# A change to a kernel

A Trainium2 kernel in Tile. Each change is traced through the code before it is run; then its result is given, and at the end why.

## The inputs

From the reference program:

~~~python
D_MODEL = 1024
BATCH = 1
SEQ = 512
DEPTH = 1
GRID_W = 64
CTX_LEN = 256
MIX_W = D_MODEL
GDN_W = MIX_W // 2
GDN_DK = 128
GDN_DV = 128
GDN_HEADS = GDN_W // GDN_DV
SSM_W = MIX_W - GDN_W
SSM_HEADDIM = 64
SSM_HEADS = SSM_W // SSM_HEADDIM
SSM_GROUPS = 2
SSM_STATE = 128
SHORT_CONV = 3
CHUNK = 64
D_FF = ((8 * D_MODEL // 3 + 127) // 128) * 128
FFN_CONV = 3
EPS = 1e-6
GDN_SPLITS = (GDN_HEADS * GDN_DK, GDN_HEADS * GDN_DK, GDN_HEADS * GDN_DV, GDN_W, 2 * GDN_HEADS, 2 * GDN_HEADS)
SSM_SPLITS = (SSM_W, SSM_W, SSM_GROUPS * SSM_STATE, SSM_GROUPS * SSM_STATE, 2 * SSM_HEADS)
IN_DIM = sum(GDN_SPLITS) + sum(SSM_SPLITS)
GDN_CONV_CH = 2 * GDN_HEADS * GDN_DK + GDN_HEADS * GDN_DV
SSM_CONV_CH = SSM_W + 2 * SSM_GROUPS * SSM_STATE
DEPTH_2 = 2
Q_BLOCK = 128
N_A = DEPTH_2 // 2
N_B = DEPTH_2 - N_A
ALPHA = (2.0 * DEPTH_2) ** 0.25
BETA = (8.0 * DEPTH_2) ** -0.25
A_HEAD_DIM = 64
A_HEADS = D_MODEL // A_HEAD_DIM
LORA_W = 64
LORA_A = 64
LORA_G = 128
def setup_inputs(seed=0):
    out = dict(first_inputs(seed))
    for name, value in second_inputs(seed + 1).items():
        if name != "x":
            out[name + "_2"] = value
    return out
def setup_inputs(seed=0):
    import zlib
    import numpy as np
    out = dict(_drawn_inputs(seed))
    spreads = {}
    factors = {'ctx': 3.745,
     'c_ctx': 5.155,
     'b_ada': 3.844,
     'norm1_g': 2.746,
     'gdn_norm_g': 6.624,
     'ssm_conv_b': 7.277,
     'ssm_D': 35.432,
     'ssm_norm_g': 4.793,
     'norm2_g': 3.63,
     'ffn_conv_b': 8.0,
     'a_w1_2': 8.0,
     'a_w2_2': 8.0,
     'a_a0_2': 7.003,
     'a_k_k_2': 19.452,
     'a_k_a_2': 5.488,
     'a_lnx_g_2': 5.904,
     'a_lnx_b_2': 8.0,
     'b_subln_g_2': 5.179}
    for name, (base, spread) in spreads.items():
        noise = np.random.default_rng([zlib.crc32(name.encode()), seed]).standard_normal(out[name].shape)
        drawn = base * np.exp(spread * noise) if base else spread * noise
        out[name] = jnp.asarray(drawn.astype(out[name].dtype))
    for name, factor in factors.items():
        out[name] = (out[name] * factor).astype(out[name].dtype)
    return out
~~~

## The kernel

This version passes the check below. Parts that the changes do not touch are left out, as marked.

~~~python
import math
from contextlib import contextmanager
import numpy as np
import concourse.bass as bass
from concourse import mybir
F32 = mybir.dt.float32
F32R = mybir.dt.float32r
AF = mybir.ActivationFunctionType
ALU = mybir.AluOpType
AX = mybir.AxisListType
PSUM = bass.MemoryType.PSUM
DRAM = bass.MemoryType.DRAM
L = 512
LC = 256
# ... lines 15 to 18 left out
EXP_M05 = math.exp(-0.5)
HALF = (slice(0, 64), slice(64, 128))
# ... lines 21 to 74 left out
def _pack(i):
# ... lines 76 to 116 left out
    vec = {
# ... lines 118 to 125 left out
        "mu": _cm(i["a_mu_2"][0]), "w0": _cm(i["a_w0_2"][0]), "a0": _cm(i["a_a0_2"][0]),
        "k_k": _cm(i["a_k_k_2"][0]), "k_a": _cm(i["a_k_a_2"][0]), "r_k": _cm(i["a_r_k_2"][0].reshape(-1)),
        "lxg": _cm(i["a_lnx_g_2"][0]), "lxb": _cm(i["a_lnx_b_2"][0]),
# ... lines 129 to 133 left out
def weave(*streams):
    done, parked = {}, []
    heap = [(0.0, i, g) for i, g in enumerate(streams)]
    while heap:
        heap.sort(key=lambda e: e[:2])
        t, i, g = heap.pop(0)
        try:
            y = next(g)
        except StopIteration:
            continue
        if isinstance(y, str):
            done[y] = t
            heap.append((t, i, g))
            back = [e for e in parked if all(n in done for n in e[3])]
            parked = [e for e in parked if e not in back]
            heap += [(max([e[0]] + [done[n] for n in e[3]]), e[1], e[2]) for e in back]
        elif isinstance(y, tuple):
            if all(n in done for n in y):
                heap.append((max([t] + [done[n] for n in y]), i, g))
            else:
                parked.append((t, i, g, y))
# ... lines 155 to 160 stand in the diff
        self.tc, self.nc, self.a, self.out = tc, tc.nc, a, out
        self.coff, self.voff, self.dbg, self.stop = coff, voff, dbg or {}, stop
        self.n = 0
        self.cost = dict.fromkeys(("pe", "dve", "act"), 0.0)
    @contextmanager
    def phase(self, banks=None, **bufs):
        self.n += 1
        kw = {"bufs": 1, "reuse_waits": "tile"}
        with self.tc.tile_pool(name=f"phase{self.n}", **kw) as p:
            self.pools.append((p, bufs))
            if banks:
                assert sum(banks.values()) <= 8
                with self.tc.tile_pool(name=f"banks{self.n}", space=PSUM, **kw) as self.ps:
                    self.banks = banks
                    yield
            else:
                yield
            self.pools.pop()
    def tile(self, tag, shape=(128, L), dt=F32):
        self.n += 1
        pool, bufs = next((p, b[tag]) for p, b in reversed(self.pools) if tag in b)
        return pool.tile(list(shape), dt, tag=tag, name=f"{tag}_{self.n}", bufs=bufs)
    def keep(self, name, shape, dt=F32):
        self.n += 1
        return self.pk.tile(list(shape), dt, tag=name, name=f"{name}_{self.n}", bufs=1)
    def scratch(self, name, shape, bufs=1):
        self.n += 1
        return self.pd.tile(list(shape), F32, tag=name, name=f"{name}_{self.n}", bufs=bufs)
    def bank(self, tag="mm"):
        self.n += 1
        return self.ps.tile([128, 512], F32, tag=tag, name=f"{tag}_{self.n}", bufs=self.banks[tag])
    def C(self, k, lo=0, hi=None):
        o, w = self.coff[k]
        return self.cst[:, o + lo:o + (w if hi is None else hi)]
    def V(self, k, lo=0, n=None):
        o, w = self.voff[k]
        return self.vec[:, o + lo:o + (w if n is None else lo + n)]
# ... lines 198 to 200 left out
    def spend(self, engine, out, least, rate):
        n = 1
        for k in out.shape[1:]:
            n *= k
        self.cost[engine] += least + n / rate
    def mm(self, out, l, r, **kw):
        full = l.dtype == F32R and r.shape[-1] >= 256
        self.spend("pe", out, 0.0, 2400.0 if full else 600.0 if l.shape[-1] > 64 else 790.0)
        self.nc.tensor.matmul(out, l, r, **kw)
# ... lines 210 to 212 left out
    def act(self, out, in_, f=AF.Identity, **kw):
        self.spend("act", out, 0.2, 1400.0)
        self.nc.scalar.activation(out, in_, f, **kw)
    def round(self, out, in_):
        self.spend("act", out, 0.2, 1400.0)
        self.nc.scalar.copy(out, in_)
    def copy(self, out, in_):
        self.spend("dve", out, 0.06, 960.0)
        self.nc.vector.tensor_copy(out, in_)
    def tt(self, out, a, b, op):
        self.spend("dve", out, 0.06, 960.0)
        self.nc.vector.tensor_tensor(out, a, b, op=op)
    def stt(self, out, a, s, b, op0, op1):
        self.spend("dve", out, 0.06, 960.0)
        self.nc.vector.scalar_tensor_tensor(out, a, s, b, op0, op1)
    def ts(self, out, a, s1, op0, s2=None, op1=None):
        self.spend("dve", out, 0.06, 960.0)
        if op1 is None:
            self.nc.vector.tensor_scalar(out, a, s1, None, op0)
        else:
            self.nc.vector.tensor_scalar(out, a, s1, s2, op0, op1)
    def recip(self, out, in_):
        self.nc.vector.reciprocal(out, in_)
    def unit(self, src, kt=8, view=None):
        nc = self.nc
        raw = self.tile("wr", (128, 1024))
        hi, lo = self.tile("wh", (128, 1024), F32R), self.tile("wl", (128, 1024), F32R)
        n = kt * 128
        nc.sync.dma_start(raw[:, :n], src.rearrange("p k m -> p (k m)"))
        self.round(hi[:, :n], raw[:, :n])
        self.tt(lo[:, :n], raw[:, :n], hi[:, :n].bitcast(F32), ALU.subtract)
        m = view or 128
        return hi.rearrange("p (k m) -> p k m", m=m), lo.rearrange("p (k m) -> p k m", m=m)
    def split(self, src, tag, n=L):
        hi, lo = self.tile(tag, (128, n), F32R), self.tile(tag, (128, n), F32R)
        self.round(hi, src)
        self.tt(lo, src, hi.bitcast(F32), ALU.subtract)
        return hi, lo
    def mm3(self, ps, wh, wl, ah, al, first, last):
        mm = self.mm
        mm(ps, wh, ah, start=first, stop=False)
        mm(ps, wh, al, start=False, stop=False)
        mm(ps, wl, ah, start=False, stop=last)
    def gemm(self, ps, w, acts, kt=8):
        hi, lo = w
        for k in range(kt):
            self.mm3(ps, hi[:, k, :], lo[:, k, :], acts[k][0], acts[k][1], k == 0, k == kt - 1)
    def add_square(self, acc, x, first, n=L):
# ... lines 261 to 263 left out
            s = self.tile("se", (128, n))
# ... lines 265 to 267 left out
        ps = self.bank("l2")
# ... lines 269 to 271 left out
        self.act(r, r, AF.Exp, scale=-0.5)
        return r
    def modulated(self, x, rstd, gs, sh, hi, lo, n=L):
        t = self.tile("ct", (128, n))
        self.stt(t, x, gs, rstd, ALU.mult, ALU.mult)
        self.act(hi, t, bias=sh)
# ... lines 278 to 280 left out
        e = self.tile("se", (128, n))
        self.act(e, x, AF.Exp, scale=-1.0)
        self.sigmoid_tail(e)
        self.tt(out, x, e, ALU.mult)
    def sigmoid_tail(self, e):
        self.ts(e, e, 1.0, ALU.add, 1e19, ALU.min)
        self.act(e, e, AF.Ln)
        self.act(e, e, AF.Exp, scale=-1.0)
# ... lines 289 to 361 left out
        rc = self.rstd_of(sc, LC)
# ... lines 363 to 377 left out
                w = self.tile("wl", (128, 1024))
# ... lines 379 to 417 left out
        self.S, self.mix = {}, []
# ... lines 419 to 424 left out
        order = [("small", 0)]
# ... lines 426 to 429 left out
        for nm, i in order:
# ... lines 431 to 440 left out
        tag, bk = (("sA", "pA"), ("hx", "mm"))[h0]
# ... lines 442 to 453 left out
    def project(self, nm, i):
        w = self.unit(self.a["w_in"][self.COLS[nm] + i])
        for which, acts, n in (("c", self.hc, LC), ("x", self.hx, L)):
# ... lines 457 to 464 left out
                o = self.tile("ct")
# ... lines 466 to 469 left out
            else:
                if which == "c":
                    if i % 2 == 0:
                        self.pair[nm, i // 2] = self.tile("x", (128, 2, LC))
# ... lines 474 to 476 left out
                t = self.tile("ct", (128, n))
# ... lines 478 to 498 left out
        ps = self.bank("l2")[:, :n]
        self.mm(ps, self.C("ones"), t, start=True, stop=True)
        self.act(t, ps, AF.Ln, bias=self.C("val", 0, 1))
        self.act(t, t, AF.Exp, scale=-0.5)
        self.stt(o, o, scale, t, ALU.mult, ALU.mult)
    def row_scalars(self, which, n):
# ... lines 505 to 507 left out
        t, sp, val, gcum = (self.tile("sA", (64, n)) for _ in range(4))
# ... lines 509 to 513 left out
        self.act(t, t, AF.Ln, bias=1.0)
# ... lines 515 to 529 left out
        for off, cs in ((0, 64), (64, 128)):
            for d in range(2):
                g = gcum[32 * d:32 * d + 32].rearrange("p (c i) -> p c i", i=cs)
                last = g[:, :, cs - 1:cs] if d == 0 else g[:, :, 0:1]
# ... lines 534 to 537 left out
        tk = self.tile("AB", (128, nb, 2, 128))
# ... lines 539 to 549 left out
        gb, ke, kd, sb, xd = (self.keep(nm + which, (128, 2, h, nb)) for nm, h in
                              (("gbias", 4), ("kesc", 4), ("kdsc", 4), ("sbias", 8), ("xsc", 8)))
        for d in range(2):
            self.tt(gb[:, d], v[:, 0, 1, d, 4:8], v[:, 0, 0, d, 0:4], ALU.subtract)
            self.tt(kd[:, d], v[:, 0, 1, d, 4:8], v[:, 1, 0, d, 0:4], ALU.add)
            self.tt(sb[:, d], v[:, 0, 1, d, 8:16], v[:, 0, 0, d, 8:16], ALU.subtract)
            self.tt(xd[:, d], v[:, 0, 1, d, 8:16], v[:, 1, 1, d, 8:16], ALU.add)
            self.act(ke[:, d], v[:, 0, 0, d, 0:4], AF.Exp)
        self.act(kd, kd, AF.Exp)
        self.act(xd, xd, AF.Exp)
        self.rows[which] = {"rh": rh, "gb": gb, "ke": ke, "kd": kd, "sb": sb, "xd": xd}
# ... lines 561 to 565 left out
    def inverse(self, src, masks, dirs, tag, bk, out=None):
        nc = self.nc
        nb = 8
        flat = lambda a: a.rearrange("p b i -> p (b i)")
        def mask(k):
            return self.C(k).unsqueeze(1).to_broadcast([128, nb, 64])
        D, off = (self.tile(tag, (128, nb, 64)) for _ in range(2))
        self.tt(D, src, mask(masks[0]), ALU.mult)
        comp, U16, pr = (self.tile("small", (128, nb, 16)) for _ in range(3))
        nc.vector.tensor_reduce(comp, D.rearrange("p b (r i) -> p b i r", r=4), AX.X, ALU.add)
        AB = self.broadcast_rows(flat(comp))
        self.copy(U16, self.C("d16").unsqueeze(1).to_broadcast([128, nb, 16]))
        self.tt(off, src, mask(masks[1]), ALU.mult)
        yield 5.0
        for j in range(15):
            yield 0.4
            for lo, hi, d in dirs:
                jj = j if d == 0 else 15 - j
                a, z = (jj + 1, 16) if d == 0 else (0, jj)
                u, o = U16[:, lo:hi, a:z], pr[:, lo:hi, a:z]
                self.tt(o, AB(jj)[:, lo:hi, a:z], U16[:, lo:hi, jj:jj + 1].to_broadcast([128, hi - lo, z - a]), ALU.mult)
                self.tt(u, u, o, ALU.subtract)
        T = self.tile(tag, (128, nb, 64))
        self.tt(D.rearrange("p b (r i) -> p b r i", r=4), U16.unsqueeze(2).to_broadcast([128, nb, 4, 16]),
                self.C("m16").rearrange("p (r i) -> p r i", r=4).unsqueeze(1).to_broadcast([128, nb, 4, 16]), ALU.mult)
        nc.vector.transpose(flat(T), flat(D))
        yield 1.5
        def prod(l, r):
            ps = self.bank(bk)
            for b in range(nb):
                for s in HALF:
                    w = l(b, s)
                    k = s if w.shape[0] == 64 else slice(0, 128)
                    self.mm(ps[s, b * 64:(b + 1) * 64], w, r[k, b, :], start=True, stop=True)
            return ps.rearrange("p (b i) -> p b i", i=64)
        ps = prod(lambda b, s: off[s, b], T)
        FT = [self.tile(tag, (128, 4, 2, 64)) for _ in range(2)]
        for i, f in enumerate(FT):
            for h, s in enumerate(HALF):
                nc.gpsimd.memset(f[HALF[1 - h], :, h], 0.0)
                self.act(f[s, :, h], ps[s, 4 * i:4 * i + 4], AF.Copy)
        yield 2.0
        W = D
        for step in range(3):
            ps = prod(lambda b, s: FT[b // 4][:, b % 4, HALF.index(s)], W)
            if step == 2 and out:
                for i, o in enumerate(out):
                    bs = slice(4 * i, 4 * i + 4)
                    for s in HALF:
                        self.tt(o[s, :, s], D[s, bs], ps[s, bs], ALU.add)
            else:
                W = (off, T, off)[step]
                self.tt(W, D, ps, ALU.add)
            yield 2.0
        return W
    def broadcast_rows(self, comp):
        nc = self.nc
        sd = self.scratch("invs", (128, 128), bufs=6)
        nc.sync.dma_start(sd, comp)
        AB = [self.tile("AB", (128, 8, 128)) for _ in range(2)]
# ... lines 626 to 629 left out
    def gdn_prep(self, which, heads, tag, bk):
# ... lines 631 to 637 left out
        R = self.rows[which]
        mm, ident = self.mm, self.C("ident")
# ... lines 640 to 668 left out
            g1 = self.tile("st", (128, 8))
# ... lines 670 to 695 left out
        def scaled(nm, d):
# ... lines 697 to 701 left out
        for d in range(2):
            pw, pu = self.bank(bk), self.bank(bk)
# ... lines 704 to 717 left out
    def gdn_chain(self, which, heads, tag, bk):
        nc, S = self.nc, self.S
        x, h0 = which == "x", heads[0]
        nbh = 4 // len(heads)
        mm = self.mm
# ... lines 723 to 725 left out
        for step in range(nch):
            for i, h in enumerate(heads):
                for d in range(2):
# ... lines 729 to 731 left out
                    W, Q = HALF[c], HALF[1 - c]
# ... lines 733 to 741 left out
                        vn = self.tile("vn", (128, 128))
# ... lines 743 to 748 left out
                        s1 = self.tile("S", (128, 128))
# ... lines 750 to 767 left out
        ms = self.tile("st", (128, 4))
        for b in range(4):
            sq = self.tile("vn", (128, 128))
            self.act(sq, o[:, b], AF.Square, accum_out=ms[:, b:b + 1])
        self.act(ms, ms, AF.Ln, scale=1.0 / 128, bias=self.C("val", 0, 1))
        self.act(ms, ms, AF.Exp, scale=-0.5)
        for b in range(4):
            self.act(o[:, b], o[:, b], AF.Copy, scale=ms[:, b:b + 1])
        ps = self.bank("l2")
        for b in range(4):
            self.tr(ps[:, b * 128:(b + 1) * 128], o[:, b, :], self.C("ident"))
        z = self.tile("ct")
# ... lines 780 to 786 left out
        R = self.rows[which]
        mm, ident = self.mm, self.C("ident")
        if x:
            xtok = [t[:, i] for t in (self.tile("wr", (128, 2, 512)) for _ in range(2)) for i in range(2)]
            bt = self.tile("wl", (128, 2, 2, 2, 128))
            btok = [bt[:, 0], bt[:, 1]]
            hs = [t[:, i] for t in (self.tile(w, (128, 2, 512)) for w in ("wh", "wh", "wl")) for i in range(2)]
# ... lines 794 to 847 left out
    def ssd_out(self, H):
        nc = self.nc
        R = self.rows["x"]
        mm = self.mm
# ... lines 852 to 861 left out
        acc, self.Y = self.tile("acc"), []
        for t in range(4):
# ... lines 864 to 872 left out
                    e = self.tile("se", (128, 4, 128))
# ... lines 874 to 885 left out
            for d in range(2):
                pe = self.bank("l2")
                r = 32 * d + 8 + 2 * t
                sp = self.tile("vn", (128, 2, 64), F32R)
# ... lines 890 to 893 left out
                po = self.bank("l2")
# ... lines 895 to 899 left out
            z = self.tile("ct")
# ... lines 901 to 907 left out
        ps = self.bank("l2")
        self.mm(ps, self.C("ones"), self.yacc, start=True, stop=True)
        r = self.tile("lt")
        self.act(r, ps, AF.Ln, scale=1.0 / 512, bias=self.C("val", 0, 1))
        self.act(r, r, AF.Exp, scale=-0.5)
# ... lines 913 to 935 left out
    def conv_glu(self):
# ... lines 937 to 942 left out
        for f0, nf in ((0, 8), (8, 8), (16, 6)):
            hid = []
            for f in range(f0, f0 + nf):
# ... lines 946 to 948 left out
                t = self.tile("ct")
# ... lines 950 to 952 left out
                pu = self.bank()
# ... lines 954 to 969 left out
    def conv2d(self, t, ps, f):
        tv = t.rearrange("p (y x) -> p y x", x=64)
        pv = ps.rearrange("p (y x) -> p y x", x=64)
        w = lambda dy, dx: self.V("fcw", 22 * (3 * (dy + 1) + dx + 1) + f, 1)
        self.act(t, ps, AF.Identity, scale=w(0, 0), bias=self.V("fcb", f, 1))
        for dy in (-1, 0, 1):
            for dx in (-1, 0, 1):
                if dy or dx:
                    y0, y1, x0, x1 = max(0, -dy), 8 - max(0, dy), max(0, -dx), 64 - max(0, dx)
                    o = tv[:, y0:y1, x0:x1]
                    self.stt(o, pv[:, y0 + dy:y1 + dy, x0 + dx:x1 + dx], w(dy, dx), o, ALU.mult, ALU.add)
    def add_stats(self, m, x):
        if m == 0:
            self.s1, self.acc = self.tile("s1"), self.tile("acc")
            self.copy(self.s1, x)
# ... lines 985 to 987 left out
    def layer_norm(self, l):
        mm, ones = self.mm, self.C("ones")
        p1, p2 = self.bank("l2"), self.bank("l2")
        mm(p1, ones, self.s1, start=True, stop=True)
        mm(p2, ones, self.acc, start=True, stop=True)
        mean, r, sq = (self.tile("lt") for _ in range(3))
        self.act(mean, p1, AF.Copy, scale=1.0 / 1024)
        self.act(sq, p1, AF.Square, scale=1.0 / 1024)
        self.stt(r, p2, 1.0 / 1024, sq, ALU.mult, ALU.subtract)
        self.ts(r, r, 0.0, ALU.max)
        self.act(r, r, AF.Ln, bias=self.C("val", 1, 2))
        self.act(r, r, AF.Exp, scale=-0.5)
        self.tt(mean, mean, r, ALU.mult)
        for k in range(8):
            x = self.x[k]
            self.tt(x, x, r, ALU.mult)
            self.tt(x, x, mean, ALU.subtract)
            self.act(x, x, AF.Identity, scale=self.V("lng", 8 * l + k, 1), bias=self.V("lnb", 8 * l + k, 1))
    def rwkv(self):
        self.rc = self.keep("rc", (128, 24))
# ... lines 1008 to 1150 stand in the diff
            ps = self.bank()
            self.gemm(ps, u, acts)
            x = self.x[m]
            if xd is not None:
                x = self.tile("ct")
                self.nc.scalar.dma_start(x, xd[m])
# ... lines 1157 to 1288 stand in the diff
    def mlp_body(self, l):
        acts = [self.split(self.x[k], "a") for k in range(8)]
        for g in range(4):
            hid = []
            for f in range(8 * g, 8 * g + 8):
                w = self.unit(self.a["w_m1"][l, f])
                ps = self.bank()
                self.gemm(ps, w, acts)
                t = self.tile("ct")
                self.act(t, ps, AF.Relu)
                hi, lo = self.tile("h", dt=F32R), self.tile("h", dt=F32R)
                self.act(hi, t, AF.Square)
                self.tt(t, t, t, ALU.mult)
                self.tt(lo, t, hi.bitcast(F32), ALU.subtract)
                hid.append((hi, lo))
            for m in range(8):
                w = self.unit(self.a["w_m2"][l, m, :, 8 * g:8 * g + 8, :])
                ps = self.bank()
                self.gemm(ps, w, hid)
                self.stt(self.x[m], self.x[m], ALPHA if g == 0 else 1.0, ps, ALU.mult, ALU.add)
# ... lines 1309 to 1319 left out
    def attention(self):
        with self.phase({"mm": 2, "pv": 2, "l2": 2, "at": 2}, a=16, vt=8, kq=6, e=6, aT=3, AB=1, w2=2, ct=3, se=3, lt=3):
            self.attention_body()
    def attention_body(self):
        nc = self.nc
        mm, ident = self.mm, self.C("ident")
        bt = self.tile("AB", (32, 2, 640))
# ... lines 1327 to 1341 left out
        spill = self.scratch("spx2", (8, 128, 512))
# ... lines 1343 to 1349 left out
            tmp = self.tile("ct")
# ... lines 1351 to 1357 left out
        outs = []
        for t in range(8):
            if t % 4 == 0:
                bias = self.tile("AB", (128, 4, 512))
# ... lines 1362 to 1372 left out
        outs = [self.split(o, "a") for o in outs]
# ... lines 1374 to 1379 left out
        l = self.tile("w2", (128, 256))
        d = self.a["lam"]
        nc.scalar.dma_start(l, bass.AP(tensor=d.tensor, offset=d.offset, ap=[[0, 128], [1, 256]]))
        p = self.tile("w2", (128, 2, 64))
        lv = l.rearrange("p (a b i) -> p a b i", a=2, b=2)
        self.tt(p, lv[:, :, 0, :], lv[:, :, 1, :], ALU.mult)
        s = self.tile("st", (128, 2))
# ... lines 1387 to 1391 left out
    def attend(self, t, k, q, bias, vt, nlam, g1):
        nc = self.nc
        mm, ident = self.mm, self.C("ident")
        po = self.bank("pv")
        for b in range(4):
            n = 128 * (b + 1)
            p, w = [], []
            for s in HALF:
# ... lines 1400 to 1402 left out
                st = self.tile("st", (128, 4))
# ... lines 1404 to 1420 left out
        ms = self.tile("st", (128, 4))
        for b in range(4):
            sq = self.tile("vn", (128, 128))
            self.act(sq, pv[:, b], AF.Square, accum_out=ms[:, b:b + 1])
        self.act(ms, ms, AF.Ln, scale=1.0 / 128, bias=self.C("val", 1, 2))
        self.act(ms, ms, AF.Exp, scale=-0.5)
        y = self.tile("ct", (128, 4, 128))
        self.tt(y, pv, ms.unsqueeze(2).to_broadcast([128, 4, 128]), ALU.mult)
        ps = self.bank("at")
# ... lines 1430 to 1432 left out
        self.act(o, ps, AF.Copy, scale=g1)
# ... lines 1434 to 1446 left out
~~~

## The check

Each version is built for the chip and then run in the instruction-level simulator with its race detector on. The run must end, and the outputs must be finite and agree with the reference within bounds. A version can fail by a data race, a semaphore race, a deadlock, NaN or inf, wrong values, a read of memory that it has not written, or a refusal by the build. The simulator fills memory that was never written with NaN and refuses most reads of bytes that still belong to an earlier tile. Tile gives a tile its slot at its first write; tiles of one tag take their slots in the order in which the code first writes them, while other ready work may be reordered; a deadlock over slots is found when the kernel is built.

## Change 1, to the kernel above

~~~diff
--- before.py
+++ after.py
@@ -155,6 +155,41 @@
         else:
             heap.append((t + y, i, g))
     assert not parked, [e[3] for e in parked]
+def schedule(cost, *streams):
+    done, parked = set(), []
+    clock = dict.fromkeys(cost, 0.0)
+    live = [(0.0, i, g) for i, g in enumerate(streams)]
+    while live:
+        now = clock["pe"]
+        late = [e for e in live if e[0] <= now]
+        e = min(late, key=lambda e: (e[1] == 0, e[0], e[1])) if late else min(live, key=lambda e: e[:2])
+        live.remove(e)
+        t, i, g = e
+        start = max(now, t)
+        before = dict(cost)
+        try:
+            y = next(g)
+        except StopIteration:
+            y = None
+        end = start
+        for k in cost:
+            if cost[k] > before[k]:
+                clock[k] = max(clock[k], start) + cost[k] - before[k]
+                end = max(end, clock[k])
+        if isinstance(y, str):
+            done.add(y)
+            back = [e for e in parked if all(n in done for n in e[3])]
+            parked = [e for e in parked if e not in back]
+            live += [(max(e[0], end), e[1], e[2]) for e in back]
+            live.append((end, i, g))
+        elif isinstance(y, tuple):
+            if all(n in done for n in y):
+                live.append((end, i, g))
+            else:
+                parked.append((end, i, g, y))
+        elif y is not None:
+            live.append((end + y, i, g))
+    assert not parked, [e[3] for e in parked]
 class Net:
     PERM = {"x": 8, "acc": 1, "s1": 1, "wr": 2, "wl": 2, "wh": 2, "small": 6, "vn": 4, "st": 10}
     def __init__(self, tc, a, out, coff, voff, dbg=None, stop=None):
@@ -1008,143 +1043,243 @@
         self.ts(self.rc[:, 0:8], self.V("w0"), -1.0, ALU.mult)
         self.ts(self.rc[:, 8:16], self.V("a0"), -1.0, ALU.mult)
         self.ts(self.rc[:, 16:24], self.V("k_a"), -1.0, ALU.mult, 1.0, ALU.add)
-        self.spill = {nm: self.scratch("sp" + nm, (8, 128, 512)) for nm in ("x", "k", "v", "kk", "kp", "pc", "rate")}
-        with self.phase(xr=8, gh=2):
-            with self.phase({"mm": 3, "l2": 1, "lo": 3, "la": 1}, xx=8, b=32, l=6, lh=2, w2=6, cm=1, ct=3, se=2, sp=6):
-                self.time_projections()
-            with self.phase({"mm": 2, "r0": 2, "r1": 2, "r2": 2}, r0=9, r1=9, r2=9, R0=4, R1=4, R2=4, AB=2, w2=6, rr=4):
+        self.xd = self.scratch("spx", (8, 128, 512))
+        with self.phase(xk=8, xs=16, gh=2, lh=2):
+            with self.phase({"mm": 2}, lw=8, ls=2, xx=3, l=8, ct=1, se=2):
+                self.token_shifts()
+            with self.phase({"mm": 2, "r0": 2, "r1": 2, "r2": 2}, r0=8, r1=8, R0=4, R1=4, AB=2, w2=6, rr=6, cm=1):
                 self.time_mix()
         with self.phase({"mm": 6, "l2": 2}, a=16, ct=2, se=3, lt=3):
             outs = [self.split(o, "a") for o in self.outs]
-            self.residual(outs, self.a["w_o1"], self.spill["x"])
+            self.residual(outs, self.a["w_o1"], self.xd)
             self.layer_norm(0)
             for k in range(8):
                 self.show(f"x3_{k}", self.x[k])
-    def time_projections(self):
+    def token_shifts(self):
         nc = self.nc
         for k in range(8):
-            nc.sync.dma_start(self.spill["x"][k], self.x[k])
-        self.cmask = self.tile("cm")
-        nc.vector.memset(self.cmask, 1.0)
-        nc.vector.memset(self.cmask.rearrange("p (c i) -> p c i", i=64)[:, :, 0:1], 0.0)
-        self.shift = {"k": [], "v": [], "r": []}
-        self.xx = []
+            nc.sync.dma_start(self.xd[k], self.x[k])
+        def halves(w):
+            hi, lo = self.tile("lw", (128, 8, 128), F32R), self.tile("lw", (128, 8, 128), F32R)
+            self.round(hi, w)
+            self.tt(lo, w, hi.bitcast(F32), ALU.subtract)
+            return hi, lo
+        maps = []
+        for nm, parts in (("w_l1", ((1, HALF[0]), (4, HALF[1]))), ("w_g1", ((5, slice(0, 128)),))):
+            raw, scaled = self.tile("wr", (128, 8, 128)), self.tile("ls", (128, 8, 128))
+            nc.sync.dma_start(raw, self.a[nm][0])
+            for m, c in parts:
+                mu = self.V("mu", 8 * m, 8).unsqueeze(2).to_broadcast([128, 8, c.stop - c.start])
+                self.tt(scaled[:, :, c], raw[:, :, c], mu, ALU.mult)
+            maps.append((self.bank(), halves(raw), halves(scaled)))
+        self.shift = {"k": [], "r": [], "v": []}
         for k in range(8):
-            t = self.tile("xx")
-            self.tt(t[:, 1:], self.x[k][:, :511], self.x[k][:, 1:], ALU.subtract)
-            self.ts(t[:, 0:1], self.x[k][:, 0:1], -1.0, ALU.mult)
-            self.xx.append(t)
-        weave(self.shifts(), self.time_gemms(), self.loras(), self.decays_and_rates())
-    def shifted(self, m, k, tag):
-        t = self.tile("ct" if m else tag)
-        self.stt(t, self.xx[k], self.V("mu", 8 * m + k, 1), self.x[k], ALU.mult, ALU.add)
-        return self.split(t, tag) if m else t
-    def shifts(self):
-        for nm, m, tag, after in (("k", 2, "b", ()), ("v", 3, "b", ("hid",)), ("r", 0, "xr", ("gh",))):
-            yield after
-            for k in range(8):
-                self.shift[nm].append(self.shifted(m, k, tag))
-                yield 1.3
-            yield "x" + nm
-    def time_gemms(self):
-        for nm in "kv":
-            yield ("x" + nm,)
-            for t in range(8):
-                ps = self.bank()
-                self.gemm(ps, self.unit(self.a["w_" + nm][t]), self.shift[nm])
-                o = self.tile("sp")
-                self.act(o, ps, AF.Copy)
-                self.nc.sync.dma_start(self.spill[nm][t], o)
-                yield 5.2
-            yield nm
-    def loras(self):
-        def first(m, w):
-            hi, lo = self.unit(self.a[w][0])
-            ps = self.bank("la")
-            for k in range(8):
-                ah, al = self.shifted(m, k, "l")
-                self.mm3(ps, hi[:, k], lo[:, k], ah, al, k == 0, k == 7)
-                yield 1.8
-            return ps
-        yield ("xk",)
-        hid = self.tile("ct")
-        ps = yield from first(1, "w_l1")
-        t = self.tile("se", (64, 512))
-        self.act(t, ps[0:64], AF.Exp, scale=2.0)
-        self.sigmoid_tail(t)
-        self.ts(hid[0:64], t, -2.0, ALU.mult, 1.0, ALU.add)
-        ps = yield from first(4, "w_l1")
+            x, d = self.x[k], self.tile("xx")
+            self.tt(d[:, 1:], x[:, :511], x[:, 1:], ALU.subtract)
+            self.ts(d[:, 0:1], x[:, 0:1], -1.0, ALU.mult)
+            xs, ds = self.split(x, "l"), self.split(d, "l")
+            for ps, w, wm in maps:
+                self.mm3(ps, w[0][:, k], w[1][:, k], *xs, k == 0, False)
+                self.mm3(ps, wm[0][:, k], wm[1][:, k], *ds, False, k == 7)
+            for nm, m in (("k", 2), ("v", 3), ("r", 0)):
+                t = self.tile("xk" if nm == "k" else "xs")
+                self.stt(t, d, self.V("mu", 8 * m + k, 1), x, ALU.mult, ALU.add)
+                self.shift[nm].append(t)
+        hid, t = self.tile("ct"), self.tile("se")
+        ps = maps[0][0]
+        self.act(t[0:64], ps[0:64], AF.Exp, scale=2.0)
+        self.sigmoid_tail(t[0:64])
+        self.ts(hid[0:64], t[0:64], -2.0, ALU.mult, 1.0, ALU.add)
         self.act(hid[64:128], ps[64:128], AF.Copy)
         self.hid = self.split(hid, "lh")
-        yield "hid"
-        yield ("xv",)
-        ps = yield from first(5, "w_g1")
         t = self.tile("se")
-        self.act(t, ps, AF.Exp, scale=-1.0)
+        self.act(t, maps[1][0], AF.Exp, scale=-1.0)
         self.sigmoid_tail(t)
         self.gh = self.split(t, "gh")
-        yield "gh"
     def second(self, t, i):
-        nc = self.nc
         w = self.tile("w2", (128, 128))
         hi, lo = self.tile("w2", (128, 128), F32R), self.tile("w2", (128, 128), F32R)
-        nc.sync.dma_start(w, self.a["w_l2"][t, :, i])
+        self.nc.sync.dma_start(w, self.a["w_l2"][t, :, i])
         self.round(hi, w)
         self.tt(lo, w, hi.bitcast(F32), ALU.subtract)
         return hi, lo
-    def decays_and_rates(self):
-        nc = self.nc
-        yield ("hid", "k")
-        for t in range(8):
-            hi, lo = self.second(t, 0)
-            pd, pr = self.bank("lo"), self.bank("lo")
-            for s, p in zip(HALF, (pd, pr)):
-                self.mm3(p, hi[s], lo[s], self.hid[0][s], self.hid[1][s], True, True)
-            k = self.tile("sp")
-            nc.sync.dma_start(k, self.spill["k"][t])
-            sg, pc = self.tile("se"), self.tile("sp")
-            self.act(sg, pd, AF.Exp, scale=-1.0, bias=self.rc[:, t:t + 1])
-            self.sigmoid_tail(sg)
-            nc.vector.tensor_tensor_scan(pc, self.cmask, sg, 0.0, ALU.mult, ALU.add)
-            nc.sync.dma_start(self.spill["pc"][t], pc)
-            yield 2.0
-            rate = self.tile("sp")
-            self.act(rate, pr, AF.Exp, scale=-1.0, bias=self.rc[:, 8 + t:9 + t])
-            self.sigmoid_tail(rate)
-            nc.sync.dma_start(self.spill["rate"][t], rate)
-            yield 1.5
-            kk, sq = self.tile("sp"), self.tile("se")
-            self.act(sq, k, AF.Square, scale=self.V("k_k", t, 1))
-            ps = self.bank("l2")
-            self.mm(ps, self.C("blk64"), sq, start=True, stop=True)
-            self.ts(sq, ps, 1e-24, ALU.max)
-            self.act(sq, sq, AF.Ln, scale=2.0 ** 24)
-            self.act(sq, sq, AF.Exp, scale=-0.5, bias=self.C("val", 3, 4))
-            self.stt(kk, k, self.V("k_k", t, 1), sq, ALU.mult, ALU.mult)
-            nc.sync.dma_start(self.spill["kk"][t], kk)
-            self.act(rate, rate, AF.Identity, scale=self.V("k_a", t, 1), bias=self.rc[:, 16 + t:17 + t])
-            self.tt(k, k, rate, ALU.mult)
-            nc.sync.dma_start(self.spill["kp"][t], k)
-            yield 2.5
     def time_mix(self):
-        self.outs, self.rr, self.last = [None] * 8, [None] * 8, None
-        def pairs(i):
-            yield 15.0 * i
-            for t in range(i, 8, 3):
-                yield from self.wkv_pair(t, i)
+        self.outs, self.kvr = [None] * 8, {}
+        self.cmask = self.tile("cm")
+        self.nc.vector.memset(self.cmask, 1.0)
+        self.nc.vector.memset(self.cmask.rearrange("p (c i) -> p c i", i=64)[:, :, 0:1], 0.0)
+        todo = list(range(8))
+        tags = (("r0", ["R0"] * 4, "r0"), ("r1", ["R1"] * 4, "r1"), ("xk", ["wh", "wl"] * 2, "r2"))
+        def pairs(tag):
+            if tag[0] == "xk":
+                yield ("k7",)
+            while todo:
+                t = todo.pop(0)
+                yield from self.wkv_pair(t, *tag)
                 self.show(f"yo_{t}", self.outs[t])
-        weave(self.receptances(), *(pairs(i) for i in range(3)))
-    def receptances(self):
-        for t in range(8):
+        schedule(self.cost, self.heads_projections(), *(pairs(g) for g in tags))
+    def heads_projections(self):
+        order = [("k", t) for t in range(8)] + [(nm, t) for t in range(8) for nm in "vr"]
+        for nm, t in order:
             w = self.tile("wr", (128, 8, 128))
-            self.nc.sync.dma_start(w, self.a["w_r"][t])
+            self.nc.sync.dma_start(w, self.a["w_" + nm][t])
             ps = self.bank()
             for k in range(8):
-                self.mm(ps, w[:, k], self.shift["r"][k], start=k == 0, stop=k == 7)
-                yield 0.9 if t < 3 else 4.0
-            self.rr[t] = o = self.tile("rr")
+                self.mm(ps, w[:, k], self.shift[nm][k], start=k == 0, stop=k == 7)
+                yield 0.0
+            self.kvr[nm, t] = o = self.tile("x" if nm == "k" else "rr")
             self.act(o, ps, AF.Copy)
-            yield f"r{t}"
+            yield f"{nm}{t}"
+    def wkv_pair(self, t, tag, tags2, bk):
+        nc, mm = self.nc, self.mm
+        tags2 = list(tags2)
+        ch = lambda a: a.rearrange("p (c i) -> p c i", i=64)
+        own, far = HALF, HALF[::-1]
+        eye = [self.C("ident", 64 * h, 64 * h + 64) for h in range(2)]
+        def double(zero=False):
+            o = self.tile(tags2.pop(0), (128, 8, 2, 64))
+            for h in range(2 if zero else 0):
+                nc.gpsimd.memset(o[far[h], :, h], 0.0)
+            return o
+        def prod(to, l, r, ps=None):
+            ps = ps or [self.bank(bk)] * 2
+            for c in range(8):
+                for h in range(2):
+                    mm(ps[h][to[h], 64 * c:64 * c + 64], l[:, 64 * c:64 * c + 64], r(c, h), start=True, stop=True)
+            return [ch(p) for p in ps]
+        def mask(k, s=slice(0, 128)):
+            return self.C(k)[s].unsqueeze(1).to_broadcast([s.stop - s.start, 8, 64])
+        w2 = self.second(t, 0)
+        yield (f"k{t}",)
+        k = self.kvr.pop(("k", t))
+        pd, pr = self.bank(bk), self.bank(bk)
+        for s, p in zip(HALF, (pd, pr)):
+            self.mm3(p, w2[0][s], w2[1][s], self.hid[0][s], self.hid[1][s], True, True)
+        sg, pc, rate, sq, kk = (self.tile(tag) for _ in range(5))
+        self.act(sg, pd, AF.Exp, scale=-1.0, bias=self.rc[:, t:t + 1])
+        self.act(sq, k, AF.Square, scale=self.V("k_k", t, 1))
+        self.act(rate, pr, AF.Exp, scale=-1.0, bias=self.rc[:, 8 + t:9 + t])
+        self.sigmoid_tail(sg)
+        self.spend("dve", sg, 0.06, 960.0)
+        nc.vector.tensor_tensor_scan(pc, self.cmask, sg, 0.0, ALU.mult, ALU.add)
+        self.sigmoid_tail(rate)
+        yield 1.0
+        ps = self.bank(bk)
+        mm(ps, self.C("blk64"), sq, start=True, stop=True)
+        EP = sg
+        self.act(EP, pc, AF.Exp, scale=-EXP_M05)
+        EN = pc
+        self.act(EN, pc, AF.Exp, scale=EXP_M05)
+        self.ts(sq, ps, 1e-24, ALU.max)
+        self.act(sq, sq, AF.Ln, scale=2.0 ** 24)
+        self.act(sq, sq, AF.Exp, scale=-0.5, bias=self.C("val", 3, 4))
+        self.stt(kk, k, self.V("k_k", t, 1), sq, ALU.mult, ALU.mult)
+        self.act(sq, rate, AF.Identity, scale=self.V("k_a", t, 1), bias=self.rc[:, 16 + t:17 + t])
+        kp = k
+        self.tt(kp, k, sq, ALU.mult)
+        EL = self.tile("st", (128, 8))
+        self.copy(EL, ch(EP)[:, :, 63])
+        A = double(True)
+        for h, s in enumerate(own):
+            self.copy(A[s, :, h, 0:1], ch(kk)[s, :, 0:1])
+            self.tt(A[s, :, h, 1:64], ch(kk)[s, :, 1:64], ch(EP)[s, :, 0:63], ALU.mult)
+        self.tt(rate, EN, rate, ALU.mult)
+        B = kk
+        self.stt(B, kk, -1.0, rate, ALU.mult, ALU.mult)
+        yield 0.5
+        inv = self.inverse(prod(own, B, lambda c, h: A[:, c, h])[0], ("n16", "po"), ((0, 8, 0),), tag, bk)
+        yield next(inv) - 3.0
+        yield (f"r{t}", f"v{t}")
+        r, v = self.kvr.pop(("r", t)), self.kvr.pop(("v", t))
+        W = double()
+        ps = prod(far, v, lambda c, h: eye[h])
+        for h, s in enumerate(far):
+            self.act(W[s, :, h], ps[h][s], AF.Copy)
+        sq = self.tile(tag)
+        self.stt(sq, r, self.V("r_k", t, 1), kp, ALU.mult, ALU.mult)
+        ps = self.bank(bk)
+        mm(ps, self.C("blk64"), sq, start=True, stop=True)
+        vb = v
+        self.tt(vb, v, ps, ALU.mult)
+        K = kp
+        self.tt(K, kp, EN, ALU.mult)
+        R = double(True)
+        for h, s in enumerate(own):
+            self.tt(R[s, :, h], ch(r)[s], ch(EP)[s], ALU.mult)
+        yield 0.3
+        ps = prod(far, K, lambda c, h: A[:, c, h])
+        for h, s in enumerate(far):
+            self.tt(A[s, :, h], ps[h][s], mask("strict", s), ALU.mult)
+        yield 0.0
+        QB = self.tile(tag, (128, 8, 64))
+        self.tt(QB, prod(own, B, lambda c, h: R[:, c, h])[0], mask("incl"), ALU.mult)
+        ps = prod(far, K, lambda c, h: R[:, c, h])
+        for h, s in enumerate(far):
+            self.tt(R[s, :, h], ps[h][s], mask("incl", s), ALU.mult)
+        yield 0.0
+        T = double()
+        ps = [self.bank(bk) for _ in range(2)]
+        prod(own, B, lambda c, h: eye[h], ps=ps)
+        for h, p in enumerate(prod(far, K, lambda c, h: eye[h], ps=ps)):
+            self.act(T[:, :, h], p, AF.Copy)
+        yield 0.0
+        out = self.tile("x")
+        self.copy(out, vb)
+        vb = out
+        U = yield from inv
+        Y = self.tile(tag, (128, 8, 64))
+        sums = self.tile("st", (128, 16))
+        for c in range(8):
+            ps = self.bank(bk)
+            px, pu, pS, py = (ps[:, 64 * i:64 * i + 64] for i in range(4))
+            def add(p, l, r, first=False):
+                for h in range(2):
+                    mm(p[own[h]], l(h), r(h), start=first, stop=True, skip_group_check=not first)
+            w = lambda h: W[:, c, h]
+            X = self.tile("vn", (128, 64))
+            if c:
+                add(px, lambda h: A[:, c, h], w, True)
+                self.copy(X, px)
+                add(py, lambda h: R[:, c, h], w)
+                if c < 7:
+                    add(pS, lambda h: eye[h], w)
+            else:
+                add(px, lambda h: A[far[h], c, h], lambda h: W[far[h], c, h], True)
+                self.copy(X, px)
+                add(py, lambda h: R[far[h], c, h], lambda h: W[far[h], c, h])
+            yield 0.3
+            add(pu, lambda h: U[own[h], c], lambda h: X[own[h]])
+            self.copy(W[own[0], c, 0], pu[own[0]])
+            self.act(W[own[1], c, 1], pu[own[1]], AF.Copy)
+            yield 0.3
+            if c < 7:
+                add(pS, lambda h: T[:, c, h], w)
+                self.ts(W[own[0], c + 1, 0], pS[own[0]], EL[own[0], c:c + 1], ALU.mult)
+                self.act(W[own[1], c + 1, 1], pS[own[1]], AF.Copy, scale=EL[own[1], c:c + 1])
+            add(py, lambda h: QB[own[h], c], lambda h: W[own[h], c, h])
+            self.act(Y[:, c], py, AF.Identity, accum_out=sums[:, c:c + 1])
+            yield 0.1
+        w2 = self.second(t, 1)
+        mu, var = sums[:, 0:8], sums[:, 8:16]
+        self.ts(mu, mu, -1.0 / 64, ALU.mult)
+        for c in range(8):
+            d = self.tile("vn", (128, 64))
+            self.act(d, Y[:, c], AF.Square, bias=mu[:, c:c + 1], accum_out=var[:, c:c + 1])
+        self.act(var, var, AF.Ln, scale=1.0 / 64, bias=self.C("val", 2, 3))
+        self.act(var, var, AF.Exp, scale=-0.5)
+        self.tt(mu, mu, var, ALU.mult)
+        for c in range(8):
+            self.act(Y[:, c], Y[:, c], AF.Identity, scale=var[:, c:c + 1], bias=mu[:, c:c + 1])
+        yield 1.0
+        ps = prod(own, Y.rearrange("p c i -> p (c i)"), lambda c, h: eye[h])[0]
+        yo = self.tile(tag)
+        self.act(yo, ps.rearrange("p c i -> p (c i)"), AF.Identity, scale=self.V("lxg", t, 1), bias=self.V("lxb", t, 1))
+        self.tt(vb, vb, yo, ALU.add)
+        ps = self.bank(bk)
+        self.mm3(ps, *w2, *self.gh, True, True)
+        self.tt(vb, vb, ps, ALU.mult)
+        self.outs[t] = vb
+        yield 0.0
     def residual(self, acts, w, xd=None):
         for m in range(8):
             u = self.unit(w[m])
@@ -1157,132 +1292,6 @@
                 self.x[m] = self.tile("x")
             self.stt(self.x[m], x, ALPHA, ps, ALU.mult, ALU.add)
             self.add_stats(m, self.x[m])
-    def wkv_pair(self, t, i):
-        nc, mm, sp = self.nc, self.mm, self.spill
-        tag, tag2 = f"r{i}", f"R{i}"
-        ch = lambda a: a.rearrange("p (c i) -> p c i", i=64)
-        own, far = HALF, HALF[::-1]
-        eye = [self.C("ident", 64 * h, 64 * h + 64) for h in range(2)]
-        def load(nm):
-            o = self.tile(tag)
-            nc.sync.dma_start(o, sp[nm][t])
-            return o
-        def double(zero=False):
-            o = self.tile(tag2, (128, 8, 2, 64))
-            for h in range(2 if zero else 0):
-                nc.gpsimd.memset(o[far[h], :, h], 0.0)
-            return o
-        def prod(to, l, r, ps=None):
-            ps = ps or [self.bank(tag)] * 2
-            for c in range(8):
-                for h in range(2):
-                    mm(ps[h][to[h], 64 * c:64 * c + 64], l[:, 64 * c:64 * c + 64], r(c, h), start=True, stop=True)
-            return [ch(p) for p in ps]
-        def mask(k, s=slice(0, 128)):
-            return self.C(k)[s].unsqueeze(1).to_broadcast([s.stop - s.start, 8, 64])
-        pc, kk, rate, kp, v = (load(nm) for nm in ("pc", "kk", "rate", "kp", "v"))
-        EP = self.tile(tag)
-        self.act(EP, pc, AF.Exp, scale=-EXP_M05)
-        EN = pc
-        self.act(EN, pc, AF.Exp, scale=EXP_M05)
-        EL = self.tile("st", (128, 8))
-        self.copy(EL, ch(EP)[:, :, 63])
-        A = double(True)
-        for h, s in enumerate(own):
-            self.copy(A[s, :, h, 0:1], ch(kk)[s, :, 0:1])
-            self.tt(A[s, :, h, 1:64], ch(kk)[s, :, 1:64], ch(EP)[s, :, 0:63], ALU.mult)
-        self.tt(rate, EN, rate, ALU.mult)
-        B = kk
-        self.stt(B, kk, -1.0, rate, ALU.mult, ALU.mult)
-        yield 4.0
-        inv = self.inverse(prod(own, B, lambda c, h: A[:, c, h])[0], ("n16", "po"), ((0, 8, 0),), tag, tag)
-        yield next(inv)
-        yield (f"r{t}",)
-        r, sq = self.rr[t], rate
-        self.stt(sq, r, self.V("r_k", t, 1), kp, ALU.mult, ALU.mult)
-        ps = self.bank(tag)
-        mm(ps, self.C("blk64"), sq, start=True, stop=True)
-        vb = self.tile("x")
-        self.tt(vb, v, ps, ALU.mult)
-        K = kp
-        self.tt(K, kp, EN, ALU.mult)
-        R = double(True)
-        for h, s in enumerate(own):
-            self.tt(R[s, :, h], ch(r)[s], ch(EP)[s], ALU.mult)
-        yield 2.0
-        ps = prod(far, K, lambda c, h: A[:, c, h])
-        for h, s in enumerate(far):
-            self.tt(A[s, :, h], ps[h][s], mask("strict", s), ALU.mult)
-        yield 1.5
-        W = double()
-        ps = prod(far, v, lambda c, h: eye[h])
-        for h, s in enumerate(far):
-            self.act(W[s, :, h], ps[h][s], AF.Copy)
-        yield 1.0
-        QB = self.tile(tag, (128, 8, 64))
-        self.tt(QB, prod(own, B, lambda c, h: R[:, c, h])[0], mask("incl"), ALU.mult)
-        ps = prod(far, K, lambda c, h: R[:, c, h])
-        for h, s in enumerate(far):
-            self.tt(R[s, :, h], ps[h][s], mask("incl", s), ALU.mult)
-        yield 2.0
-        T = double()
-        ps = [self.bank(tag) for _ in range(2)]
-        prod(own, B, lambda c, h: eye[h], ps=ps)
-        for h, p in enumerate(prod(far, K, lambda c, h: eye[h], ps=ps)):
-            self.act(T[:, :, h], p, AF.Copy)
-        yield 1.5
-        U = yield from inv
-        Y = self.tile(tag, (128, 8, 64))
-        sums = self.tile("st", (128, 16))
-        for c in range(8):
-            ps = self.bank(tag)
-            px, pu, pS, py = (ps[:, 64 * i:64 * i + 64] for i in range(4))
-            def add(p, l, r, first=False):
-                for h in range(2):
-                    mm(p[own[h]], l(h), r(h), start=first, stop=True, skip_group_check=not first)
-            w = lambda h: W[:, c, h]
-            if c:
-                add(px, lambda h: A[:, c, h], w, True)
-                add(py, lambda h: R[:, c, h], w)
-                if c < 7:
-                    add(pS, lambda h: eye[h], w)
-            else:
-                add(px, lambda h: A[far[h], c, h], lambda h: W[far[h], c, h], True)
-                add(py, lambda h: R[far[h], c, h], lambda h: W[far[h], c, h])
-            X = self.tile("vn", (128, 64))
-            self.copy(X, px)
-            add(pu, lambda h: U[own[h], c], lambda h: X[own[h]])
-            self.copy(W[own[0], c, 0], pu[own[0]])
-            self.act(W[own[1], c, 1], pu[own[1]], AF.Copy)
-            if c < 7:
-                add(pS, lambda h: T[:, c, h], w)
-                self.ts(W[own[0], c + 1, 0], pS[own[0]], EL[own[0], c:c + 1], ALU.mult)
-                self.act(W[own[1], c + 1, 1], pS[own[1]], AF.Copy, scale=EL[own[1], c:c + 1])
-            add(py, lambda h: QB[own[h], c], lambda h: W[own[h], c, h])
-            self.act(Y[:, c], py, AF.Identity, accum_out=sums[:, c:c + 1])
-            yield 1.6
-        w2 = self.second(t, 1)
-        mu, var = sums[:, 0:8], sums[:, 8:16]
-        self.ts(mu, mu, -1.0 / 64, ALU.mult)
-        for c in range(8):
-            d = self.tile("vn", (128, 64))
-            self.act(d, Y[:, c], AF.Square, bias=mu[:, c:c + 1], accum_out=var[:, c:c + 1])
-        yield 2.0
-        self.act(var, var, AF.Ln, scale=1.0 / 64, bias=self.C("val", 2, 3))
-        self.act(var, var, AF.Exp, scale=-0.5)
-        self.tt(mu, mu, var, ALU.mult)
-        for c in range(8):
-            self.act(Y[:, c], Y[:, c], AF.Identity, scale=var[:, c:c + 1], bias=mu[:, c:c + 1])
-        ps = prod(own, Y.rearrange("p c i -> p (c i)"), lambda c, h: eye[h])[0]
-        yield 3.0
-        yo = self.tile(tag)
-        self.act(yo, ps.rearrange("p c i -> p (c i)"), AF.Identity, scale=self.V("lxg", t, 1), bias=self.V("lxb", t, 1))
-        self.tt(vb, vb, yo, ALU.add)
-        ps = self.bank(tag)
-        self.mm3(ps, *w2, *self.gh, True, True)
-        self.tt(vb, vb, ps, ALU.mult)
-        self.outs[t] = vb
-        yield 1.5
     def mlp(self, l):
         with self.phase({"mm": 6, "l2": 2}, a=16, h=32, ct=4, se=3, lt=3):
             self.mlp_body(l)
~~~

### Trace

1. Hunks in order.
 - `schedule` is added: Python only, it orders generator emission using `self.cost`.
 - `rwkv`: seven spill scratches become `self.xd`. The phases become outer `xk=8, xs=16, gh=2, lh=2`, an inner `mm:2` phase for `token_shifts`, and an inner 2+2+2+2 bank phase for `time_mix`.
 - `token_shifts` replaces `time_projections`: tags lw, ls, xx, l, ct, se, and two `mm` banks.
 - `heads_projections` replaces the k/v/r projections: wr, mm, and x for k, rr for v and r.
 - `wkv_pair` keeps k, v, r on chip. Its third stream takes tag `xk` and `["wh", "wl"] * 2`. In the chunk loop the copy of X moves directly behind px.
 - The old `wkv_pair` is removed.

2. Algebra of `token_shifts`. The old code fed x + mu·d to the LoRA weights; the new code adds W·x and (mu·W)·d. `self.V("mu", 8 * m, 8)` is 8 columns, broadcast to [128,8,64] or [128,8,128], matching `raw[:, :, c]`. Columns 0:64 of `w_l1` take m=1 and 64:128 take m=4, and `ps[0:64]` and `ps[64:128]` are read accordingly. The result is the same function.

3. PSUM groups there. For k=0 the first `mm3` has start True and stop False, and the second has start False. For k=3 neither starts nor stops. For k=7 the second ends with stop True. Each map has its own `mm` bank (two slots, two maps), so no start clears the other's bits. Closed.

4. Slots there. `lw`: 2 maps × 2 `halves` × 2 = 8 of 8, all live. `ls` 2 of 2 and `wr` 2 of 2. `l`: four per k, 8 slots. `xx`: one per k, 3 slots. `ct`: one hid. `se`: two. `xk` gets 8, and `xs` gets v and r, 16. All fit.

5. Who writes what `heads_projections` reads? `self.shift[nm][k]` is written by `stt` in all eight trips. `w_k`, `w_v`, `w_r` go into a (128,8,128) tile. The old `unit` rearranged the same `w_k`/`w_v` entries as "p k m", and `w_r` already loaded this shape. Both operands are F32, so the split is not needed.

6. Tag `x`, 8 slots. Originals x[0..7] are last read in `token_shifts` (spill DMA, `d`, `split`, `stt`), so k0..k7 follow. Then `out = self.tile("x")` is a ninth tile: can it wait for ever? `kp = k` and `K = kp`; the last read of K is the `prod(far, K, ...)` for T, written before `self.copy(out, vb)`. Each pair gives back its own k slot before its `out` is needed. For pair 0, k0 is free; for pair 7, k7. Closed.

7. Tag `rr`, 6 slots, order v0 r0 v1 r1 v2 r2 v3. v3 needs a release. `todo.pop(0)` gives t in order and at most three pairs are open, so a pair t needing v_t, r_t sees at most two earlier open pairs, four tiles. r ends at R; v ends at the copy to `out`. Projections held up by v3 hold only `mm`, `wr` and `rr`. Pairs take neither `wr` nor `mm`. No cycle.

8. Tags `r0`, `r1`, `xk`, 8 slots per pair. First-write order: sg, sq, rate, pc, kk, D, off (7), then sq2 (8). QB is ninth: by then sq (last read `kp`) and rate (last read B) are free. At T, FT, FT the live set is D, off, QB, T, FT0, FT1, since kk, pc and sg were last read earlier in the code. Y and yo come after D, T and FT end. The fall from 9 slots to 8 holds.

9. Does the third stream's `xk` overwrite shift tiles still needed? `yield ("k7",)` delays its first emission until all 64 k matmuls are written, so the releases depend only on earlier instructions. For its large tiles A and R take `wh`, W and T take `wl`, two slots each. `unit` is not called in this phase. Closed.

10. `AB=2` with three streams, each inverse needing two, and `small=6`. Suspicion: can a later pair's `pr` be written in code before an earlier pair's, while the earlier holds precedence in `AB`? That would be a cycle. Every pair runs the same step list; engine clocks in `schedule` only rise, so a follower's ready time at a step is not below its leader's, and the parks on k, r, v complete in t order. Pair 0 resumes at r0, pair 1 at r1, pair 2 at r2. The order in AB and in `small` therefore agrees. Live in `small`: U16 and pr for three pairs is 6, and comp frees after `nc.sync.dma_start(sd, comp)`, which needs no AB. Closed, with some reliance on the schedule.

11. `w2`, 6 slots: pairs 0 and 1 hold hi, lo (4), pair 2 has raw and hi (6), and lo waits. The release is pair 0's or 1's `mm3`, written earlier (k0 and k1 precede k7) and needing only `hid` and its own banks. Near the end, `second(t, 1)` is held across one yield, and the path to its `mm3` takes no `w2`. `vn`: three X live at most, four slots; d tiles are never read. `st`: two per pair, 6 of 10.

12. In-place names. `EP = sg` is written after the scan reads sg; `EN = pc` after EP reads pc. `sq` becomes the k_a factor after kk used it, and raw `rate` remains for B. A reads kk before B overwrites it. `vb = v` is scaled after `prod(far, v, ...)` made W. `U = yield from inv` resumes a generator advanced once and returns `off`. The values match the old code.

13. Chunk loop. px has start=True in both partition halves, clearing the bank's bits as the Trainium skill's PSUM page says; py, pu, pS then overwrite on first write and add later. At c=0 pS gets only T·w; at c=3 eye·w then T·w; at c=7 none. Moving `self.copy(X, px)` before py puts a DVE read between PE writes of one bank, a collision if unordered; the dependency tracking serialises two engines on one bank. Values are unaffected. The own half of W[:, c] is written at c−1 and replaced by the copies of pu before T and QB read it, and c=0 reads only `far`.

14. Banks: 2+2+2+2 = 8. In a pair pd, pr, then a third waits for pd's read by `sg`; later each product is read before the next but one. T takes two.

15. Space. The time_mix phase holds xk 16, xs 32, gh 4, lh 4, r0/r1 32, R0/R1 32, AB 8, w2 3, rr 12, cm 2 = 145 KiB. The old phase with `xx=8, b=32` held 143 with its outer tags. The permanent tags add about 50. Constants and kept tiles are left out, so the total cannot be formed; growth is about 2 KiB.

16. Weighing. No certain fault appears. The riskiest new access is the third stream's use of `xk` slots, closed by `yield ("k7",)`. Residual risk lies in the slot order of step 10 and the unseen space total. Forecast: the version passes.

Verdict before the run: it passes the check (chance of passing: 80 in 100).

### Result

The version failed with a data race.

~~~text
PsumBankConflict: PSUM bank conflict (core 0): PE WRITE(r0_1969_9838) and the earlier PE WRITE(r0_1969_9838) both use PSUM bank 3, partitions 0-31, and nothing orders them: the earlier instruction is PE instruction #4574 and engine PE is only synchronized with PE instructions through #4572. PSUM collision: two Tensor Engine matmuls from different row tiles (stationary operands at SBUF partitions 64 and 0, tiling mode 64x64) write the same PSUM bank quadrant (partitions 0-63 and 0-63) without ordering. The PE array runs different row tiles of one tiling mode concurrently; on trn2 this is NRT error 1004 (PSUM_COLLISION) at 4 or more fp32 columns per matmul and silently wrong sums at 1-2 columns.
Prior Instruction I-9843 :  PE Matmult wait:S[DVE_49]>=1858 out=[dt.float32@r0_1969_9838_set+192:[[512, 64], [1, 64]]] in=[dt.float32@R0_1925_9404_set+65536:[[1024, 64], [1, 64]], dt.float32@R0_1929_9430_set+65536:[[1024, 64], [1, 64]]] start_tensor_calc=False stop_tensor_calc=True tile_size=(64, 64) tile_position=(64, 0) 
Current Instruction I-9848 :  PE Matmult out=[dt.float32@r0_1969_9838_set+64:[[512, 64], [1, 64]]] in=[dt.float32@vn_1970_9839_set:[[64, 64], [1, 64]], dt.float32@r0_1860_9151_set:[[512, 64], [1, 64]]] start_tensor_calc=False stop_tensor_calc=True tile_size=(64, 64) tile_position=(0, 0) 
~~~

## Trying a fix

Both matmuls named write `r0_1969` on partitions 0-63. The earlier, at +192, is `py` of chunk 0 for h=0: `R[far[h], c, h]` starts at SBUF partition 64 (65536/1024). The current one, at +64, is `pu`: `X[own[h]]` and `U` start at 0. Neither waits for the other. Formerly `self.copy(X, px)` followed `py`; as a VectorE read of that bank it waited for `py`, and `pu` waited for X. Change 1 moved the copy in front of `py`, so X vouches only for `px`; h=1 is the same with tiles swapped. One repair is a cross-engine wait between `py` and `pu`; restoring the order in the `else` branch supplies it. For `c > 0`, `py` takes all 128 rows, another tiling mode, so the early copy stays.

~~~diff
--- before.py
+++ after.py
@@ -1246,6 +1246,6 @@
             else:
                 add(px, lambda h: A[far[h], c, h], lambda h: W[far[h], c, h], True)
+                add(py, lambda h: R[far[h], c, h], lambda h: W[far[h], c, h])
                 self.copy(X, px)
-                add(py, lambda h: R[far[h], c, h], lambda h: W[far[h], c, h])
             yield 0.3
             add(pu, lambda h: U[own[h], c], lambda h: X[own[h]])
~~~

The copy now waits for both halves of `py` through the bank, and `pu` waits for the copy, as in the version that passed. No tile, slot or start flag changes. The remaining risk is in chunks 1 to 7, where `pu` in 64x64 mode follows `py` and `pS` in 128x64 mode with no wait; the message speaks of row tiles of one tiling mode, which these are not. Later pairs have not yet been run. Chance of passing: 80 in 100.

The patched version passed the check.

The pass confirms that placing the copy behind `py` in the `else` branch orders `py` before `pu` for both halves (the patched version was not run on a chip). It cures the fault rather than quieting the check. It gives up the early copy of X in chunk 0 alone; chunks 1 to 7 keep it, and the run reports no conflict there (chunk 7 writes no `pS`, so there `pu` follows `py` alone). A cross-engine wait is not the only possible repair: a separate bank for chunk 0's `py` would also keep the two row tiles apart. No other printed place needs the same change.

## Why change 1 failed

The deciding rule is in the message and in the Trainium skill's PSUM page: TensorE writes from different row tiles of one tiling mode into one bank and quadrant must be synchronized by software. Between two TensorE accesses to a bank of one tile, with no other engine's access to it between them, Tile gives queue order and no more. A chip can be harmed: these writes have 64 columns, above the four from which the collision is an error.

The trace in hindsight. Step 13 went wrong. It saw the move, "puts a DVE read between PE writes of one bank", and closed it with "the dependency tracking serialises two engines on one bank. Values are unaffected." It tested PE against DVE and never PE against PE, and did not ask what the copy's old place had been ordering. Step 16 then placed the residual risk in the slot order and the space total, and left this pair out.

The printed code showed it: the step even noted that "c=0 reads only `far`", without comparing those partitions with the `own` ones that `pu` reads.

Step 10's claim that a follower's ready time is never below its leader's is asserted rather than proved. The failing version reached the simulator and the patched version passed, so no slot deadlock was found at build, but that does not establish the argument. The recounted slots of step 8 and the 145 and 143 KiB of step 15 hold.

To carry over. When a change moves a PSUM read on another engine from between two groups of matmuls into one bank, list the operand and output partitions of the matmuls it used to separate. If they are different row tiles of one tiling mode writing the same bank and quadrant, queue order does not replace the wait that the read supplied.
